# A change to a kernel

A Trainium2 kernel in Tile. Each change is traced through the code before it is run; then its result is given, and at the end why.

## The inputs

From the reference program:

~~~python
D_MODEL = 1024
BATCH = 1
SEQ = 2048
DEPTH = 1
MEM_LEN = 256
D_MIX = 2 * D_MODEL
EPS = 1e-6
ATT_HEADS = 8
ATT_KV_HEADS = 2
ATT_HEAD_DIM = 64
ATT_Q_W = ATT_HEADS * ATT_HEAD_DIM
ATT_KV_W = ATT_KV_HEADS * ATT_HEAD_DIM
WINDOW = 128
ATT_BLOCK = 128
ROPE_THETA = 500000.0
ROPE_DIM = ATT_HEAD_DIM // 4
SSD_HEADS = 16
SSD_HEAD_DIM = 64
SSD_WIDTH = SSD_HEADS * SSD_HEAD_DIM
SSD_GROUPS = 2
SSD_STATE = 128
SSD_CONV = 5
SSD_CHUNK = 128
SSD_XBC_W = SSD_WIDTH + 2 * SSD_GROUPS * SSD_STATE
SSD_DT_W = 2 * SSD_HEADS
XATT_HEADS = 4
XATT_HEAD_DIM = 128
XATT_W = XATT_HEADS * XATT_HEAD_DIM
D_FF = 4 * D_MODEL
IN_SPLITS = [ATT_Q_W, ATT_KV_W, ATT_KV_W, SSD_WIDTH, SSD_XBC_W, SSD_DT_W, XATT_W]
D_IN = ATT_Q_W + 2 * ATT_KV_W + SSD_WIDTH + SSD_XBC_W + SSD_DT_W + XATT_W
kernel_name = "hybrid_swa_ssd_memxattn_block"
_drawn_inputs = setup_inputs
def setup_inputs(seed: int = 0) -> dict:
    key = jax.random.key(seed)
    ks = jax.random.split(key, 24)
    nrm = lambda k, shape, fan_in: jax.random.normal(k, shape, jnp.float32) * (fan_in ** -0.5)
    gain = lambda k, n: 1.0 + 0.02 * jax.random.normal(k, (DEPTH, n), jnp.float32)
    dt0 = jnp.exp(jax.random.uniform(ks[10], (DEPTH, 2, SSD_HEADS), jnp.float32,
                                     minval=np.log(1e-3), maxval=np.log(1e-1)))
    dt_bias = dt0 + jnp.log(-jnp.expm1(-dt0))
    a_log = jnp.log(jax.random.uniform(ks[11], (DEPTH, 2, SSD_HEADS), jnp.float32,
                                       minval=1.0, maxval=16.0))
    return {
        "x": jax.random.normal(ks[0], (BATCH, SEQ, D_MODEL), jnp.float32),
        "mem": jax.random.normal(ks[1], (BATCH, MEM_LEN, D_MODEL), jnp.float32),
        "norm_mix_w": gain(ks[2], D_MODEL),
        "w_in": nrm(ks[3], (DEPTH, D_MODEL, D_IN), D_MODEL),
        "q_norm_w": gain(ks[4], ATT_HEAD_DIM),
        "k_norm_w": gain(ks[5], ATT_HEAD_DIM),
        "attn_sink": 0.5 * jax.random.normal(ks[6], (DEPTH, ATT_HEADS), jnp.float32),
        "conv_w": nrm(ks[7], (DEPTH, SSD_CONV, SSD_XBC_W), SSD_CONV),
        "conv_b": 0.02 * jax.random.normal(ks[8], (DEPTH, SSD_XBC_W), jnp.float32),
        "dt_bias_f": dt_bias[:, 0],
        "dt_bias_b": dt_bias[:, 1],
        "a_log_f": a_log[:, 0],
        "a_log_b": a_log[:, 1],
        "ssd_d": 1.0 + 0.1 * jax.random.normal(ks[9], (DEPTH, SSD_HEADS), jnp.float32),
        "ssd_norm_w": gain(ks[12], SSD_WIDTH),
        "mem_norm_w": gain(ks[13], D_MODEL),
        "w_mem_kv": nrm(ks[14], (DEPTH, D_MODEL, 2 * XATT_W), D_MODEL),
        "xq_norm_w": gain(ks[15], XATT_HEAD_DIM),
        "xk_norm_w": gain(ks[16], XATT_HEAD_DIM),
        "w_out": nrm(ks[17], (DEPTH, D_MIX, D_MODEL), D_MIX),
        "norm_mlp_w": gain(ks[18], D_MODEL),
        "w_mlp_up": nrm(ks[19], (DEPTH, D_MODEL, D_FF), D_MODEL),
        "w_mlp_down": nrm(ks[20], (DEPTH, D_FF, D_MODEL), D_FF),
    }
def setup_inputs(seed=0):
    import zlib
    import numpy as np
    out = dict(_drawn_inputs(seed))
    spreads = {}
    factors = {'norm_mix_w': 2.956,
     'q_norm_w': 8.0,
     'k_norm_w': 8.0,
     'attn_sink': 8.0,
     'conv_b': 2.95,
     'ssd_norm_w': 4.731,
     'mem_norm_w': 8.0,
     'xq_norm_w': 8.0,
     'xk_norm_w': 8.0,
     'norm_mlp_w': 3.536}
    for name, (base, spread) in spreads.items():
        noise = np.random.default_rng([zlib.crc32(name.encode()), seed]).standard_normal(out[name].shape)
        drawn = base * np.exp(spread * noise) if base else spread * noise
        out[name] = __import__('jax').numpy.asarray(drawn.astype(out[name].dtype))
    for name, factor in factors.items():
        out[name] = (out[name] * factor).astype(out[name].dtype)
    return out
~~~

## The kernel

This version passes the check below. Parts that the changes do not touch are left out, as marked.

~~~python
import heapq
import numpy as np
import concourse.bass as bass
import concourse.tile as tile
from concourse import mybir
from concourse.masks import make_identity
from concourse._compat import with_exitstack
F32 = mybir.dt.float32
F32R = mybir.dt.float32r
I32 = mybir.dt.int32
AF = mybir.ActivationFunctionType
ALU = mybir.AluOpType
AX = mybir.AxisListType
PSUM = bass.MemoryType.PSUM
DRAM = bass.MemoryType.DRAM
P = 128
D = 1024
T = 2048
NJ = T // P
KT = D // P
HALF = 1024
HJ = HALF // P
BLK = 512
NFF = 32
NCH = 4
ORDER = (1, 5, 6, 3, 7, 2, 4)
EPS = 1e-6
NEG = -1.0e30
NXC = 12
COLS = (("w_mix", 8), ("w_mem", 8), ("w_mlp", 8), ("w_ssd", 8), ("cw", 60), ("cb", 12), ("sd", 8), ("cos", 128), ("sin", 128))
ROWS = (("qw", 64), ("kw", 64), ("xqw", 128), ("xkw", 128), ("sink", 8), ("dtb", 32), ("al", 32))
NCOL, NROW = sum(n for _, n in COLS), sum(n for _, n in ROWS)
XST_W = 1280
CELL = 32
class View:
    def __init__(self, home, ap):
        self.home, self.ap = home, ap
        self.dtype = ap.dtype
    def __getitem__(self, k):
        return View(self.home, self.ap[k])
    def __getattr__(self, name):
        if name not in ("rearrange", "bitcast", "unsqueeze", "broadcast_to"):
            raise AttributeError(name)
        return lambda *a, **k: View(self.home, getattr(self.ap, name)(*a, **k))
    @property
    def shape(self):
        return self.ap.shape
    @property
    def psum(self):
        return isinstance(self.home, int)
# ... lines 51 to 53 left out
class Program:
    RAW = {"DVE": 130, "ACT": 250, "POOL": 105, "PE": 0, "SP": 0}
    LAT = {("PE", "ACT"): 200, ("PE", "DVE"): 200, ("PE", "POOL"): 225, ("ACT", "DVE"): 145, ("ACT", "PE"): 262,
# ... lines 57 to 72 left out
    def shape(self, n, dt):
        if (n, dt) not in self.blanks:
            self.blanks[n, dt] = self.blank.dram_tensor(f"blank{len(self.blanks)}", [P, n], dt, kind="Internal").ap()
        return self.blanks[n, dt]
    def use(self, region, n, dt, use):
# ... lines 78 to 81 left out
        def make():
            self.made[key] = self.pool.tile([P, n], dt, tag=region, name=f"{region}_{use}")
# ... lines 84 to 92 left out
    def psum(self):
        self.nvid += 1
        return View(self.nvid, self.bank0)
# ... lines 96 to 123 left out
        lo, hi = starts // cell, (starts + run - 1) // cell
# ... lines 125 to 129 left out
    def free(x):
        n = 1
        for d in (x.ap.ap if isinstance(x, View) else x.ap)[1:]:
            n *= d[1]
        return n
# ... lines 135 to 179 left out
        def dep(i, lat):
            if deps.get(i, -1) < lat:
                deps[i] = lat
# ... lines 183 to 311 left out
    def schedule(self):
        self.plan()
        order, bank, ops = self.order, self.bank, self.ops
        tiles = [self.ppool.tile([P, 512], F32, name=f"bank{b}", tag=f"bank{b}") for b in range(self.nbanks)]
        def fix(x):
            if not isinstance(x, View):
                return x
            t = tiles[bank[x.home]] if x.psum else self.made[x.home]
            ap = bass.AP(tensor=t.tensor, offset=x.ap.offset, ap=x.ap.ap)
            return ap if ap.dtype == x.dtype else ap.bitcast(x.dtype)
# ... lines 322 to 326 left out
    def __init__(self, prog, real, eng):
        self._p, self._r, self._e = prog, real, eng
    def __getattr__(self, name):
        fn = getattr(self._r, name)
        return lambda *a, **k: self._p.add(self._e, fn, name, a, k)
class Memory:
    def __init__(self, prog):
        self.prog, self.tags, self.count, self.uses, self.size = prog, {}, {}, {}, {}
    def use(self, region, dt, **tags):
        size = {t: -(-n // CELL) * CELL for t, (n, _) in tags.items()}
        total = sum(size[t] * b for t, (_, b) in tags.items())
        k = self.uses[region] = self.uses.get(region, -1) + 1
        self.size[region] = max(self.size.get(region, 0), total)
        v = self.prog.use(region, total, dt, k)
        at = 0
        for t, (_, b) in tags.items():
            self.tags[t] = (v, at, size[t], b, dt)
            self.count[t] = 0
            at += size[t] * b
    def tile(self, shape, dt, tag):
        v, at, n, k, held = self.tags[tag]
        i = self.count[tag]
        self.count[tag] += 1
        need = int(np.prod(shape[1:]))
        assert need <= n and dt == held, (tag, need, n, dt)
        at += (i % k) * n
        v = v[:shape[0], at:at + need]
        axes = "abcde"[:len(shape) - 1]
        if len(axes) > 1:
            v = v.rearrange("p (%s) -> p %s" % (" ".join(axes), " ".join(axes)), **dict(zip(axes, shape[1:])))
        return v
class Hybrid:
    def __init__(self, ctx, tc, a):
        self.ctx, self.tc, self.a = ctx, tc, a
        sb = ctx.enter_context(tc.tile_pool(name="sb", bufs=1))
        pp = ctx.enter_context(tc.tile_pool(name="pp", bufs=1, space=PSUM))
        self.nc = Program(tc, sb, pp, 8)
        self.mem = Memory(self.nc)
    def load(self, out, in_):
        return self.nc.sync.dma_start(out, in_)
    def store(self, out, in_):
        return self.nc.sync.dma_start(out, in_)
    def split(self, hi, lo, src, scale=None, pool=False):
        nc = self.nc
        if scale is None:
            nc.scalar.copy(hi, src)
            (nc.gpsimd if pool else nc.vector).tensor_tensor(lo, src, hi.bitcast(F32), ALU.subtract)
        else:
            nc.scalar.activation(hi, src, AF.Copy, scale=scale)
            nc.vector.scalar_tensor_tensor(lo, src, scale, hi.bitcast(F32), ALU.mult, ALU.subtract)
    def weights(self, pool, src, shape, pre="w", gp=False):
        nw = int(np.prod(shape))
        raw = pool.tile([P, 1024], F32, "raw" if pre == "w" else pre + "r")
        hi = pool.tile([P, 1024], F32R, pre + "h")
        lo = pool.tile([P, 1024], F32R, pre + "l")
        self.load(raw[:, :nw], src)
        self.split(hi[:, :nw], lo[:, :nw], raw[:, :nw], pool=gp)
        v = lambda t: t[:, :nw].rearrange("p (a b) -> p a b", a=shape[0])
        return v(hi), v(lo)
    def rsqrt(self, pool, v, n):
        nc = self.nc
        y = pool.tile([P, 32], F32, "nr_y")[:, :n]
        h = pool.tile([P, 32], F32, "nr_h")[:, :n]
        t = pool.tile([P, 32], F32, "nr_t")[:, :n]
        nc.vector.tensor_scalar(y.bitcast(I32), v.bitcast(I32), -0.5, 1597463007.0, ALU.mult, ALU.add)
        nc.vector.tensor_scalar(h, v, -0.5, None, ALU.mult)
        for _ in range(3):
            nc.vector.tensor_tensor(t, y, y, ALU.mult)
            nc.vector.tensor_tensor(t, t, h, ALU.mult)
            nc.vector.scalar_tensor_tensor(y, t, 1.5, y, ALU.add, ALU.mult)
        return y
    def ps(self):
        return self.nc.psum()
    def constants(self):
# ... lines 401 to 405 left out
        def c(name, shape):
            return self.mem.tile([P] + shape, F32, "c_" + name)
        self.ident = c("ident", [P])
# ... lines 409 to 424 left out
        cols, rows = c("cols", [NCOL]), c("rows", [NROW])
        self.load(cols, a["cols"])
        def cut(t, table, name, shape=None):
            at = sum(n for k, n in table[:[k for k, _ in table].index(name)])
            v = t[:, at:at + dict(table)[name]]
            return v.rearrange("p (a b) -> p a b", a=shape[0]) if shape else v
# ... lines 431 to 439 left out
        self.acs = c("acs", [NJ, 32])
# ... lines 441 to 451 left out
    def memory(self):
        m = self.mem
        m.use("small", F32, nr_y=(32, 3), nr_h=(32, 3), nr_t=(32, 3), nr_v=(32, 3), xmx=(32, 2), xsm=(32, 2),
              amx=(32, 3), ang=(32, 3), asm=(32, 3), aes=(32, 3), rm=(32, 1), s2=(32, 2))
    def memory1(self):
        m = self.mem
        for i, (h, l) in enumerate((("X0", "X1"), ("X2", "X3"))):
            m.use(h, F32R, **{f"xh{k}": (1024, 1) for k in range(4 * i, 4 * i + 4)})
            m.use(l, F32R, **{f"xl{k}": (1024, 1) for k in range(4 * i, 4 * i + 4)})
        m.use("W0", F32R, wh=(1024, 4))
        m.use("W1", F32R, wl=(1024, 4))
        m.use("A0", F32R, kmh=(1024, 1), kml=(1024, 1), xqh=(512, 1), xql=(512, 1), kt=(512, 1), ko=(512, 1))
        m.use("A1", F32R, qt=(1024, 1), qs=(1024, 1), mh=(512, 2), ml=(512, 2))
        m.use("B", F32, pre=(1030, 2), cacc=(1026, 2), stg=(1024, 2), tm=(512, 3), bbt=(256, 2))
        m.use("Z", F32, raw=(1024, 2), rrow=(1024, 1), vd=(160, 1), kk=(128, 1), rp_u=(128, 1))
        m.use("C", F32, state=(1024, 2), vm=(1024, 1), rp_w=(128, 1))
    def memory2(self):
# ... lines 469 to 472 left out
        m.use("Z", F32, zwr=(1024, 1), zraw=(512, 2), zrow=(512, 1), zt=(512, 2))
        m.use("A1", F32R, mv=(1024, 1), sr=(P, 1), sel=(P, 3), qs=(512, 2), kw=(768, 2))
        m.use("X2", F32, xb=(1536, 2), y=(512, 2))
        m.use("X3", F32, ap=(1536, 2), ysq=(512, 1), ao=(256, 2))
# ... lines 477 to 480 left out
    def memory3(self):
        m = self.mem
        for i, (h, l) in enumerate((("X0", "X1"), ("A0", "A1"), ("X2", "X3"), ("W0", "W1"))):
            m.use(h, F32R, **{f"woh{i}": (1024, 4)})
            m.use(l, F32R, **{f"wol{i}": (1024, 4)})
        m.use("Z", F32, raw=(1024, 3))
        m.use("B", F32, row=(1024, 4), xn=(1024, 3), ar=(512, 2))
        m.use("C", F32, mb=(512, 6))
        m.use("E", F32R, ms=(1024, 3))
        m.use("late", F32R, ah=(512, 4), al=(512, 4))
# ... lines 491 to 505 left out
    def scratch(self):
        dp = self.ctx.enter_context(self.tc.tile_pool(name="dram", bufs=1, space=DRAM))
        d = lambda name, shape, dt=F32: dp.tile(shape, dt, name=name, tag=name)
        self.r_d = d("r_d", [T])
        self.xbc_d = d("xbc_d", [NJ, P, NXC, P])
        self.xst_d = d("xst_d", [NJ, P, XST_W])
        self.v_d = d("v_d", [NJ, P, P])
        self.k_d = d("k_d", [P, 4, T])
        self.q_d = d("q_d", [NJ, P, 8 * P])
        self.row_d = d("row_d", [2, NJ, 2, 2, 8, 2, P])
        self.erow_d = d("erow_d", [NJ, 2, 2, 8, P])
        self.pb_d = d("pb_d", [NJ, P, D])
        self.z_d = d("z_d", [NJ, P, 8, P])
        self.mix_d = d("mix_d", [NJ, P, 16, P])
        self.x1_d = d("x1_d", [T, D])
        self.xc_d = d("xc_d", [2, 8, 2, 4, P, BLK])
    def bcast(self, ap, shape):
        return ap.unsqueeze(2).broadcast_to(shape)
    def over(self, ap, n):
        return ap.unsqueeze(1).broadcast_to([P, n, ap.shape[1]])
    def head_norm(self, pool, ps, nh, hd, r, w, out):
        nc = self.nc
        v3 = lambda t: t.rearrange("p (h d) -> p h d", h=nh)
        sq = pool.tile([P, 512], F32, "tm")[:, :nh * hd]
        nc.scalar.activation(sq, ps, AF.Square, scale=r)
        v = pool.tile([P, 16], F32, "nr_v")[:, :nh]
        nc.vector.reduce_sum(v, v3(sq), axis=AX.X)
        nc.vector.tensor_scalar(v, v, 1.0 / hd, EPS, ALU.mult, ALU.add)
        rs = self.rsqrt(pool, v, nh)
        nc.vector.tensor_scalar(rs, rs, r, None, ALU.mult)
        nc.vector.tensor_tensor(v3(out), v3(ps), self.over(w, nh), ALU.mult)
        nc.gpsimd.tensor_tensor(v3(out), v3(out), self.bcast(rs, [P, nh, hd]), ALU.mult)
    def rope(self, pool, t, nh, j):
        nc = self.nc
        tv = t.rearrange("p (h d) -> p h d", h=nh)
        pair = tv[:, :, 0:16].rearrange("p h (b e) -> p h b e", b=2)
        u = pool.tile([P, 8, 2, 8], F32, "rp_u")[:, :nh]
        w = pool.tile([P, 8, 2, 8], F32, "rp_w")[:, :nh]
        full = lambda x: x.unsqueeze(1).unsqueeze(1).broadcast_to([P, nh, 2, 8])
        nc.gpsimd.tensor_tensor(u, pair, full(self.cos[:, j, :]), ALU.mult)
        nc.gpsimd.tensor_tensor(w, pair, full(self.sin[:, j, :]), ALU.mult)
        nc.gpsimd.tensor_tensor(tv[:, :, 0:8], u[:, :, 0, :], w[:, :, 1, :], ALU.subtract)
        nc.gpsimd.tensor_tensor(tv[:, :, 8:16], u[:, :, 1, :], w[:, :, 0, :], ALU.add)
    def mm3(self, out, sh, sl, mh, ml, first, last):
        mm = self.nc.tensor.matmul
        mm(out, sh, mh, start=first, stop=False)
        mm(out, sh, ml, start=False, stop=False)
        mm(out, sl, mh, start=False, stop=last)
    def mem_kv(self, pool):
        nc, a = self.nc, self.a
        rm = self.mem.tile([P, 2], F32, "rm")
        for m in range(2):
            raw = pool.tile([P, 1024], F32, "stg")
            self.load(raw, a["mem"][m * P:(m + 1) * P, :])
            nc.scalar.activation(raw, raw, AF.Square, accum_out=rm[:, m:m + 1])
        nc.vector.tensor_scalar(rm, rm, 1.0 / D, EPS, ALU.mult, ALU.add)
        nc.vector.tensor_copy(rm, self.rsqrt(pool, rm, 2))
        self.kmh = pool.tile([P, 4, 256], F32R, "kmh")
        self.kml = pool.tile([P, 4, 256], F32R, "kml")
        self.vm = pool.tile([P, 2, 512], F32, "vm")
        ps = [[self.ps() for _ in range(2)] for _ in range(2)]
        for g in range(4):
            raw = pool.tile([P, BLK], F32, "stg")
            self.load(raw, a["mem_T"][g // 2][:, (g % 2) * BLK:(g % 2 + 1) * BLK])
            mh = pool.tile([P, BLK], F32R, "mh")
            ml = pool.tile([P, BLK], F32R, "ml")
            for kk in range(2):
                s = slice(kk * 256, (kk + 1) * 256)
                self.split(mh[:, s], ml[:, s], raw[:, s], self.w_mem[:, g * 2 + kk:g * 2 + kk + 1])
            for half in range(2):
                wh, wl = self.weights(pool, a["w_mem"][half, g], (2, 512))
# ... lines 577 to 581 left out
        for half in range(2):
            for m in range(2):
# ... lines 584 to 586 left out
                km = pool.tile([P, 512], F32, "tm")
# ... lines 588 to 593 left out
    def kv_products(self, pool, t0, tts, w, ps):
# ... lines 595 to 600 left out
        for k in range(KT):
# ... lines 602 to 605 left out
            if len(self.xh) <= k:
                raw = pool.tile([P, 1024], F32, rings[k])
                self.load(raw, a["xT"][k, :, t0:t0 + HALF])
                h = pool.tile([P, 1024], F32R, f"xh{k}")
                l = pool.tile([P, 1024], F32R, f"xl{k}")
# ... lines 611 to 616 left out
    def kv_park(self, pool, ps, tts):
        buf = pool.tile([P, D], F32, "state")
        for i, tt in enumerate(tts):
            v = buf[:, i * 288:(i + 1) * 288]
            self.nc.scalar.copy(v, ps[tt][:, :288])
            ps[tt] = v
    def x_square(self, pool, j):
        ring = "raw" if j < HJ else ("pre", "pre", "stg", "stg", "raw", "raw", "pre", "pre")[j - HJ]
        raw = pool.tile([P, 1024], F32, ring)
        self.load(raw, self.a["x"][j * P:(j + 1) * P, :])
        self.nc.scalar.activation(raw, raw, AF.Square, accum_out=self.r1[:, j:j + 1])
    def x_stats(self, pool, t0):
# ... lines 629 to 633 left out
        self.r_row = pool.tile([P, HALF], F32, "rrow")
        diag = pool.tile([P, HALF], F32, "vm" if t0 else "stg")
# ... lines 636 to 643 left out
    def xbc_col(self, pool, t0, c, w=None):
# ... lines 645 to 647 left out
        pre = pool.tile([P, 1030], F32, "pre")
# ... lines 649 to 669 left out
        acc = pool.tile([P, 1026], F32, "cacc")[:, :n]
# ... lines 671 to 688 left out
        st = pool.tile([P, 1024], F32, "stg")
# ... lines 690 to 698 left out
    def mid_tile(self, pool):
        nc = self.nc
        for b in range(2):
            src = pool.tile([P, 640], F32, "pre")
            self.load(src.rearrange("p (c t) -> p c t", c=5), self.xbc_d[HJ][:, b * 5:b * 5 + 5, :])
            dst = pool.tile([P, 640], F32, "stg")
            for c0, c1 in ((0, 4), (4, 5)):
                pt = self.ps()
                for c in range(c0, c1):
                    nc.tensor.transpose(pt[:, (c - c0) * P:(c - c0 + 1) * P], src[:, c * P:(c + 1) * P], self.ident)
                nc.scalar.copy(dst[:, c0 * P:c1 * P], pt[:, :(c1 - c0) * P])
            self.store(self.xst_d[HJ][:, b * 640:(b + 1) * 640], dst)
    def tm_weights(self, pool, src, ngroups, per, width, w):
        for g in range(ngroups):
            n = min(per, KT - g * per)
            wh, wl = self.weights(pool, src[g][:, :n * width], (n, width), gp=True)
            w += [(wh[:, i, :], wl[:, i, :]) for i in range(n)]
    def tm_product(self, ps, tt, w):
        s = slice(tt * P, (tt + 1) * P)
        for k in range(KT):
            self.mm3(ps, self.xh[k][:, s], self.xl[k][:, s], w[k][0], w[k][1], k == 0, k == KT - 1)
    def kvdt_tile(self, pool, t0, tt, ps):
# ... lines 721 to 723 left out
        vd = pool.tile([P, 160], F32, "vd")
        nc.scalar.activation(vd, ps[:, 128:288], AF.Copy, scale=r)
        self.store(self.v_d[j], vd[:, 0:P])
        nc.vector.tensor_tensor(self.dt[:, j, :], vd[:, P:160], self.dtb, ALU.add)
        kk = pool.tile([P, P], F32, "kk")
        self.head_norm(pool, ps[:, 0:P], 2, 64, r, self.kw, kk)
        self.rope(pool, kk, 2, j)
        kt = pool.tile([P, 2, 2, 2, 64], F32R, "kt")
        k3 = kk.rearrange("p (g d) -> p g d", g=2)
        for u in range(2):
            nc.scalar.copy(kt[:, :, 0, u, :], k3)
        for u in range(2):
            nc.vector.tensor_tensor(kt[:, :, 1, u, :], k3, kt[:, :, 0, 0, :].bitcast(F32), ALU.subtract)
        pt = self.ps()
        ktv = kt.bitcast(F32).rearrange("p g h u d -> p (g h) (u d)")
        for i in range(4):
            nc.tensor.transpose(pt[:, i * P:(i + 1) * P], ktv[:, i, :], self.ident)
        ko = pool.tile([P, 4, P], F32R, "ko")
        nc.scalar.copy(ko, pt.rearrange("p (i t) -> p i t", i=4))
        self.store(self.k_d[:, :, j * P:(j + 1) * P], ko.bitcast(F32))
    def dt_half(self, pool, t0):
        nc = self.nc
# ... lines 746 to 748 left out
        buf = pool.tile([P, 1024], F32, "stg")
# ... lines 750 to 764 left out
        pv = ps.rearrange("p (x j h) -> p x j h", x=2, j=HJ)
        acs = self.acs[:, js, :]
        for d, tri in ((0, self.triU), (1, self.triL)):
            nc.tensor.matmul(pv[:, 0, :, d * 16:d * 16 + 16], tri, e[:, :, d * 16:d * 16 + 16], start=True, stop=True)
        nc.tensor.matmul(pv[:, 1], self.ones, e, start=True, stop=True)
        nc.vector.tensor_copy(acs, pv[:, 0])
        nc.vector.tensor_tensor(q, pv[:, 1], acs, ALU.subtract)
        nc.scalar.activation(q, q, AF.Exp)
        nc.vector.tensor_tensor(self.wst[:, js, :], q, x, ALU.mult)
        nc.scalar.activation(self.dec[:, js, :], pv[:, 1], AF.Exp)
        nc.vector.tensor_scalar(p, x, 1e-37, None, ALU.max)
        nc.scalar.activation(p, p, AF.Ln)
        nc.vector.tensor_tensor(s, acs, p, ALU.subtract)
        for b in range(2):
            ab = acs[:, b * 4:b * 4 + 4, :].rearrange("p j (d g c u) -> p j d g c u", d=2, g=2, u=2)
            jj = slice(j0 + b * 4, j0 + b * 4 + 4)
            heads = [pool.tile([P, 4, 2, 2, 8], F32, "tm") for _ in range(2)]
            by_pair = pool.tile([P, 4, 2, 2, 2, 4], F32, "tm")
            for g in range(2):
                for v, t in zip((acs, s), heads):
                    nc.vector.tensor_copy(t[:, :, g], v[:, b * 4:b * 4 + 4, :].rearrange("p j (d g h) -> p j d g h", d=2, g=2)[:, :, :, g])
                for u in range(2):
                    nc.vector.tensor_copy(by_pair[:, :, g, u], ab[:, :, :, g, :, u])
            pt, pe = self.ps(), self.ps()
            for n, t in enumerate(heads):
                nc.tensor.transpose(pt[:, n * P:(n + 1) * P], t.rearrange("p j g d h -> p (j g d h)"), self.ident)
            nc.tensor.transpose(pe[:, :P], by_pair.rearrange("p j g u d c -> p (j g u d c)"), self.ident)
            hi, lo = pool.tile([P, 2 * P], F32R, "xqh"), pool.tile([P, 2 * P], F32R, "xql")
            er = pool.tile([P, P], F32, "tm")
            self.split(hi, lo, pt[:, :2 * P])
            nc.scalar.activation(er, pe[:, :P], AF.Exp)
            for i, t in enumerate((hi, lo)):
                for n in range(2):
                    self.store(self.row_d[n, jj, :, :, :, i, :].rearrange("j g d h t -> (j g d h) t"),
                               t[:, n * P:(n + 1) * P].bitcast(F32))
            self.store(self.erow_d[jj].rearrange("j g u x t -> (j g u x) t"), er)
    def q_tile(self, pool, t0, tt, w):
        nc = self.nc
        j = t0 // P + tt
        ps = self.ps()
        self.tm_product(ps, tt, w)
        q = pool.tile([P, 512], F32, "tm")
        self.head_norm(pool, ps, 8, 64, self.r1[:, j:j + 1], self.qw, q)
        self.rope(pool, q, 8, j)
        qt = pool.tile([P, 1024], F32R, "qt")
        qv = qt.rearrange("p (h x d) -> p h x d", h=8, x=2)
        q3 = q.rearrange("p (h d) -> p h d", h=8)
        self.split(qv[:, :, 0, :], qv[:, :, 1, :], q3)
        qs = pool.tile([P, 1024], F32R, "qs")
        for b in range(2):
            pt = self.ps()
            for i in range(4):
                h = b * 4 + i
                nc.tensor.transpose(pt[:, i * P:(i + 1) * P], qt[:, h * P:(h + 1) * P].bitcast(F32), self.ident)
            nc.scalar.copy(qs[:, b * BLK:(b + 1) * BLK], pt)
        self.store(self.q_d[j], qs.bitcast(F32))
    def xattn_tile(self, pool, t0, tt, w):
        nc = self.nc
# ... lines 823 to 826 left out
        q = pool.tile([P, 512], F32, "tm")
        self.head_norm(pool, ps, 4, P, self.r1[:, j:j + 1], self.xqw, q)
        pt = self.ps()
        for h in range(4):
            nc.tensor.transpose(pt[:, h * P:(h + 1) * P], q[:, h * P:(h + 1) * P], self.ident)
        qh = pool.tile([P, 512], F32R, "xqh")
        ql = pool.tile([P, 512], F32R, "xql")
        self.split(qh, ql, pt)
        mx = self.mem.tile([P, 4], F32, "xmx")
        sm = self.mem.tile([P, 4], F32, "xsm")
        pr = pool.tile([P, 1024], F32, "pre")
        for b in range(2):
            s2 = self.ps()
            for i in range(2):
                h = b * 2 + i
                s = slice(h * P, (h + 1) * P)
                self.mm3(s2[:, i * 256:(i + 1) * 256], qh[:, s], ql[:, s], self.kmh[:, h, :], self.kml[:, h, :],
                         True, True)
            nc.vector.reduce_max(mx[:, b * 2:b * 2 + 2], s2.rearrange("p (h m) -> p h m", h=2), axis=AX.X)
            nc.vector.tensor_scalar(mx[:, b * 2:b * 2 + 2], mx[:, b * 2:b * 2 + 2], -sc, None, ALU.mult)
# ... lines 847 to 853 left out
        pT = pool.tile([P, 1024], F32, "cacc")
        for m in range(2):
            pt = self.ps()
            for h in range(4):
                nc.tensor.transpose(pt[:, h * P:(h + 1) * P], pr[:, h * 256 + m * P:h * 256 + (m + 1) * P], self.ident)
            nc.scalar.copy(pT[:, m * 512:(m + 1) * 512], pt)
        po = self.ps()
        for h in range(4):
# ... lines 862 to 864 left out
        xo = pool.tile([P, 512], F32, "tm")
        nc.scalar.copy(xo, po)
        self.store(self.mix_d[j][:, 4:8, :], xo.rearrange("p (h t) -> p h t", h=4))
    def state_step(self, pool, j, d, xs, bt, tag):
        nc = self.nc
        hs = slice(d * 16, d * 16 + 16)
        xw = pool.tile([P, 1024], F32, tag)
        v3 = lambda t: t.rearrange("p (h d) -> p h d", d=64)
        nc.gpsimd.tensor_tensor(v3(xw), v3(xs), self.bcast(self.wst[:, j, hs], [P, 16, 64]), ALU.mult)
        new = pool.tile([P, D], F32, "state")
# ... lines 875 to 881 left out
    def back_chunk(self, pool, j):
        if j:
            xs = pool.tile([P, 1024], F32, "stg")
            self.load(xs, self.xst_d[j][:, 0:1024])
            bt = pool.tile([P, 256], F32, "bbt")
            self.load(bt, self.xst_d[j][:, 1024:1280])
        if j < NJ - 1:
            self.store(self.pb_d[j], self.sb)
        if j:
            self.state_step(pool, j, 1, xs, bt, "stg")
    def stage1(self):
# ... lines 893 to 897 left out
        self.sb = pool.tile([P, D], F32, "state")
# ... lines 899 to 941 left out
    def z_block(self, pool, b):
        nc, a = self.nc, self.a
        self.zxh, self.zxl = [], []
        for k in range(KT):
            raw = pool.tile([P, BLK], F32, "zraw")
            self.load(raw, a["xT"][k, :, b * BLK:(b + 1) * BLK])
            h = pool.tile([P, BLK], F32R, "zxh")
            l = pool.tile([P, BLK], F32R, "zxl")
# ... lines 950 to 952 left out
        self.z_row = pool.tile([P, BLK], F32, "zrow")
        self.load(self.z_row, self.r_d[b * BLK:(b + 1) * BLK].rearrange("(o n) -> o n", o=1).broadcast_to([P, BLK]))
    def z_first(self, pool):
        self.zxh, self.zxl = [h[:, :BLK] for h in self.xh], [l[:, :BLK] for l in self.xl]
        self.z_row = self.r_row[:, :BLK]
        for c in range(8):
            self.z_col(pool, 0, c, self.z_weights(pool, c, "w"), "tm")
    def z_weights(self, pool, c, pre="zw"):
        return self.weights(pool, self.a["w_z"][c], (KT, P), pre)
    def z_col(self, pool, b, c, w, out="zt"):
# ... lines 963 to 971 left out
        zt = pool.tile([P, BLK], F32, out)
        nc.vector.scalar_tensor_tensor(zt, ps, 0.5, row, ALU.mult, ALU.mult)
        self.store(self.z_d[b * 4:b * 4 + 4, :, c, :].rearrange("j p t -> p j t"), zt.rearrange("p (j t) -> p j t", j=4))
    def att_load(self, pool, j, kv):
        lo, hi = max(j - 1, 0), min(j + 1, NJ - 1)
        n = hi - lo + 1
        qs = pool.tile([P, 4, P], F32R, "qs")
        self.load(qs.bitcast(F32).rearrange("p h t -> p (h t)"), self.q_d[j][:, kv * BLK:(kv + 1) * BLK])
        kk = pool.tile([P, 2, 3 * P], F32R, "kw")
        self.load(kk[:, :, :n * P].bitcast(F32), self.k_d[:, kv * 2:kv * 2 + 2, lo * P:(hi + 1) * P])
        vv = pool.tile([P, 3, 64], F32, "vw")
        self.load(vv[:, :n, :], self.v_d[lo:hi + 1, :, kv * 64:kv * 64 + 64].rearrange("j t c -> t j c"))
        return n, lo - j + 1, qs, kk, vv
    def att_unit(self, pool, j, kv):
# ... lines 986 to 988 left out
        pr = pool.tile([P, 4, 3 * P], F32, "ap")[:, :, :w]
        mx = self.mem.tile([P, 4], F32, "amx")
        ng = self.mem.tile([P, 4], F32, "ang")
        sm = self.mem.tile([P, 4], F32, "asm")
        es = self.mem.tile([P, 4], F32, "aes")
        sk = self.sink[:, kv * 4:kv * 4 + 4]
        mask = self.mask[:, m0 * P:m0 * P + w]
        for i in range(4):
            ps = self.ps()[:, :w]
            nc.tensor.matmul(ps, qs[:, i, :], kk[:, 0, :w], start=True, stop=False)
            nc.tensor.matmul(ps, qs[:, i, :], kk[:, 1, :w], start=False, stop=True)
            nc.vector.tensor_tensor_reduce(pr[:, i, :], ps, mask, 1.0, NEG, ALU.add, ALU.max, mx[:, i:i + 1])
        nc.vector.tensor_tensor(mx, mx, sk, ALU.max)
        nc.vector.tensor_scalar(ng, mx, -1.0, None, ALU.mult)
        nc.vector.tensor_tensor(es, sk, mx, ALU.subtract)
        nc.scalar.activation(es, es, AF.Exp)
        for i in range(4):
# ... lines 1006 to 1010 left out
        pT = pool.tile([P, 3, 512], F32, "apT")
        for blk in range(n):
            pt = self.ps()
            for i in range(4):
                o = (i % 2) * 2 + i // 2
                nc.tensor.transpose(pt[:, o * P:(o + 1) * P], pr[:, i, blk * P:(blk + 1) * P], self.ident)
            nc.scalar.copy(pT[:, blk, :], pt)
        po = self.ps()
        for half in range(2):
# ... lines 1020 to 1022 left out
        ao = pool.tile([P, 256], F32, "ao")
        nc.scalar.copy(ao, po[:, :256])
        self.store(self.mix_d[j][:, kv * 2:kv * 2 + 2, :], ao.rearrange("p (c t) -> p c t", c=2))
    def ssd_load(self, pool, j):
        xb = pool.tile([P, NXC, P], F32, "xb")
        self.load(xb, self.xbc_d[j])
        xs = pool.tile([P, XST_W], F32, "xs")
        self.load(xs, self.xst_d[j])
        pb = pool.tile([P, D], F32, "pb")
        if j < NJ - 1:
            self.load(pb, self.pb_d[j])
        zj = pool.tile([P, 8, P], F32, "zj")
        self.load(zj, self.z_d[j])
        return xb, xs, pb, zj
    def ssd_unit(self, pool, j, g, ld):
        nc = self.nc
        if g == 0:
            ld.append(self.ssd_load(pool, j))
        hf = slice(g * 8, g * 8 + 8)
        t = lambda tag, n=1024: pool.tile([P, n], F32, tag)
        mv, sr = self.mv, self.sr
        for d in range(2):
            o = 64 * g + 32 * d
            self.load(mv[o:o + 2].bitcast(F32).rearrange("p (h t) -> p h t", h=8), self.row_d[0, j, g, d].rearrange("h l t -> l h t"))
            self.load(sr[o + 2:o + 18].bitcast(F32), self.row_d[1, j, g, d].rearrange("h l t -> (h l) t"))
        ee = t("ee")
        for u in range(2):
            self.load(ee[u * 64:u * 64 + 64], self.erow_d[j, g, u].rearrange("(o x) t -> o (x t)", o=1).broadcast_to([64, 1024]))
        ef, eb = ee[:, :BLK], ee[:, BLK:]
        xb, xs, pb, zj = ld[0]
        zg = zj[:, g * 4:g * 4 + 4, :].rearrange("p c t -> p (c t)")
# ... lines 1054 to 1057 left out
        pc = self.ps()
        nc.tensor.matmul(pc[:, :P], bT, cT, start=True, stop=True)
        fr, bk = t("fr"), t("bk")
        q4 = lambda x: x.rearrange("p (h l) -> p h l", h=4)
        ident, *masks = self.sel
        for q in range(2):
            s = slice(q * BLK, (q + 1) * BLK)
            for d, to in ((0, fr), (1, bk)):
                pp = self.ps()
                o = 64 * g + 32 * d
                nc.tensor.matmul(pp, sr[o:o + 18], mv[o:o + 18, s], start=True, stop=False)
                nc.tensor.matmul(pp, ident, self.over(masks[d], 4), start=False, stop=True)
                nc.scalar.activation(to[:, s], pp, AF.Exp)
            nc.gpsimd.tensor_tensor(fr[:, s], fr[:, s], bk[:, s], ALU.add)
            nc.vector.tensor_tensor(q4(fr[:, s]), q4(fr[:, s]), self.over(pc[:, :P], 4), ALU.mult)
        xw = t("xw", 512)
        v3 = lambda x: x.rearrange("p (h d) -> p h d", d=64)
        gs = slice(g * BLK, (g + 1) * BLK)
        nc.gpsimd.tensor_tensor(v3(xw), v3(xs[:, gs]), self.bcast(self.wst[:, j, hf], [P, 8, 64]), ALU.mult)
# ... lines 1077 to 1079 left out
        for c in range(4):
            o = slice(c * P, (c + 1) * P)
            i = slice(g * BLK + c * P, g * BLK + (c + 1) * P)
            if j:
                nc.tensor.matmul(pf[:, o], st[:, o], cT, start=True, stop=True)
            if j < NJ - 1:
                nc.tensor.matmul(pq[:, o], pb[:, i], cT, start=True, stop=True)
        pd = self.ps()
        for h in range(8):
            u, c = h % 2, h // 2
            nc.tensor.matmul(pd[u * 64:u * 64 + 64, c * P:(c + 1) * P], xs[:, g * BLK + h * 64:g * BLK + h * 64 + 64],
                             fr[:, h * P:(h + 1) * P], start=True, stop=True)
        pn = self.ps()
        if j < NJ - 1:
            nc.tensor.matmul(pn, xs[:, 1024 + g * P:1024 + (g + 1) * P], xw, start=True, stop=True)
        if j:
            nc.vector.tensor_tensor(ef, ef, pf, ALU.mult)
        if j < NJ - 1:
            nc.vector.tensor_tensor(eb, eb, pq, ALU.mult)
            new = pool.tile([P, BLK], F32, f"sf{g}")
            nc.gpsimd.tensor_tensor(v3(new), v3(st), self.bcast(self.dec[:, j, hf], [P, 8, 64]), ALU.mult)
            nc.vector.tensor_tensor(new, new, pn, ALU.add)
            self.sf[g] = new
        if 0 < j < NJ - 1:
            nc.gpsimd.tensor_tensor(ef, ef, eb, ALU.add)
        y = t("y", 512)
# ... lines 1106 to 1115 left out
        nc.gpsimd.tensor_tensor(sq[:, :P], sq[:, :P], sq[:, P:256], ALU.add)
        self.store(self.mix_d[j][:, 8 + g * 4:12 + g * 4, :], y3)
        pg = self.ps()
        nc.tensor.matmul(pg[:, 0:1], sq[:, :P], self.ones[:, 0:1], start=True, stop=True)
        nc.vector.tensor_copy(self.ssg[:, j, g:g + 1], pg[:, 0:1])
    def stage2(self):
# ... lines 1122 to 1124 left out
        self.mv, self.sr = pool.tile([P, 1024], F32R, "mv"), pool.tile([P, P], F32R, "sr")
        for t, raw, o in ((self.sr, pool.tile([P, P], F32, "cu"), 1024), (self.mv, pool.tile([P, 1024], F32, "fr"), 0)):
            self.load(raw, self.a["pick"][:, o:o + raw.shape[1]])
            nc.scalar.copy(t, raw)
        self.sel = [pool.tile([P, P], F32R, "sel") for _ in range(3)]
        for t, src in zip(self.sel, (self.ident, self.mask[:, :P], self.mask[:, 2 * P:])):
            nc.scalar.copy(t, src)
        self.sf = []
        for g in range(2):
            st = pool.tile([P, BLK], F32, f"sf{g}")
# ... lines 1135 to 1151 left out
    def out_weights(self, pool, k):
        raw = pool.tile([P, D], F32, "raw")
        hi = pool.tile([P, D], F32R, f"woh{k // 4}")
        lo = pool.tile([P, D], F32R, f"wol{k // 4}")
        self.load(raw, self.a["w_out"][k])
        self.split(hi, lo, raw, self.w_ssd[:, k - 8:k - 7] if k >= 8 else None)
        return hi, lo
    def out_pair(self, pool, tts, w, later):
# ... lines 1160 to 1162 left out
        for tt in tts:
            t = pool.tile([P, D], F32, "row")
            self.load(t, self.a["x"][tt * P:(tt + 1) * P, :])
            acc.append(t)
        for grp in range(4):
            a = []
            for tt in tts:
                raw = pool.tile([P, BLK], F32, "ar")
                hi = pool.tile([P, BLK], F32R, "ah")
                lo = pool.tile([P, BLK], F32R, "al")
# ... lines 1173 to 1203 left out
    def mid(self, pool, h, i, tts, acc):
        nc = self.nc
        s2 = self.mem.tile([P, 2], F32, "s2")
        xn = []
        for n, tt in enumerate(tts):
            self.store(self.x1_d[tt * P:(tt + 1) * P, :], acc[n])
            t = pool.tile([P, D], F32, "xn")
# ... lines 1211 to 1217 left out
        for kh in range(2):
            for n in range(2):
# ... lines 1220 to 1223 left out
                blk[kh, n] = pool.tile([P, BLK], F32, "mb")
# ... lines 1225 to 1227 left out
        tmp = [pool.tile([P, BLK], F32, "mb")]
        for m in ORDER:
            src = self.right(m, blk, tmp).rearrange("p (a k t) -> p a k t", a=2, k=2)
            st = pool.tile([P, 2, 2, 2, P], F32R, "ms")
# ... lines 1232 to 1286 left out
    def hilo(self, pool, src, tag):
        hi = pool.tile([P, 1024], F32R, tag + "h")
        lo = pool.tile([P, 1024], F32R, tag + "l")
        self.split(hi, lo, src)
        return hi, lo
    def weight_side(self, pool, w, side):
        raw, s = {}, {}
        order = ((0, 0), (1, 0), (1, 1), (0, 1)) if side == self.left else ((0, 0), (0, 1), (1, 1), (1, 0))
        for n, ij in enumerate(order):
            for p in range(2):
                t = pool.tile([P, 1024], F32, "wr0" if n < 2 else "wr1")
                self.load(t, w[ij[0], ij[1], p])
                raw.setdefault(p, {})[ij] = t
        for p in range(2):
            s[p] = [pool.tile([P, 1024], F32, "ws")]
        return lambda m, p: self.hilo(pool, side(m, raw[p], s[p]), "w")
    def mlp_up(self, pool, h, c):
        nc = self.nc
        u = {ij: pool.tile([P, 4, BLK], F32, f"u{n // 2}") for n, ij in enumerate(((0, 0), (1, 1), (0, 1), (1, 0)))}
        make = self.weight_side(pool, self.a["w_up"][c], self.left)
        def left(m, p):
            return [t.rearrange("p (f k m) -> p f k m", f=4, k=2) for t in make(m, p)]
        def right(m, p):
            x = pool.tile([P, 4, 2, 2, P], F32R, f"xr{p}")
            self.load(x.bitcast(F32).rearrange("p i h k t -> p i (h k t)"), self.xc_d[h, m, p].rearrange("i p c -> p i c"))
            return [[x[:, :, l, k, :] for k in range(2)] for l in range(2)]
        def evac(m, t, ps):
            to = {1: (0, 0), 2: (0, 0), 5: (1, 1), 7: (1, 1), 6: (0, 1), 3: (0, 1), 4: (1, 0)}[m]
            v = u[to][:, t, :]
            if m in (1, 5, 6):
                nc.scalar.copy(v, ps)
                return
            if m == 4:
                nc.scalar.activation(v, ps, AF.Relu)
            else:
                nc.vector.tensor_tensor(v, v, ps, ALU.add)
                nc.scalar.activation(v, v, AF.Relu)
            nc.scalar.activation(v, v, AF.Square)
        self.seven(left, right, evac)
        return u
    def mlp_down(self, pool, h, c, u, acc, out):
        nc = self.nc
        make = self.weight_side(pool, self.a["w_down"][c], self.right)
        s = [[pool.tile([P, 1024], F32, "us")] for _ in range(2)]
        a = [{(j, i): u[i, j].rearrange("p f t -> p (f t)")[:, p * 1024:(p + 1) * 1024] for i in range(2) for j in range(2)}
             for p in range(2)]
        def left(m, p):
            return [t.rearrange("p (k t m) -> p t k m", k=2, t=4) for t in self.hilo(pool, self.left(m, a[p], s[p]), "u")]
        def right(m, p):
            return [[t[:, k * BLK:(k + 1) * BLK] for k in range(2)] for t in make(m, p)]
        def evac(m, t, ps):
            i, j = {1: (0, 0), 2: (0, 0), 5: (1, 1), 7: (1, 1), 6: (0, 1), 3: (0, 1), 4: (1, 0)}[m]
            o = acc[i * 4 + t][:, j * BLK:(j + 1) * BLK]
            nc.vector.tensor_tensor(o, o, ps, ALU.add)
            if c == NCH - 1 and m in (2, 3, 7, 4):
                r = h * HALF + (i * 4 + t) * P
                self.store(out[r:r + P, j * BLK:(j + 1) * BLK], o)
        self.seven(left, right, evac)
    def stage3(self, out):
# ... lines 1346 to 1357 left out
        for _ in later:
            pass
        self.memory4()
        for h in range(2):
            acc = []
            for tt in range(HJ):
                t = pool.tile([P, D], F32, "acc")
# ... lines 1365 to 1370 left out
def hybrid_kernel(ctx, tc, a, out):
    k = Hybrid(ctx, tc, a)
    k.scratch()
    k.memory()
    k.stage1()
    k.stage2()
    k.stage3(out)
    k.nc.schedule()
def kernel(**inputs):
    import concourse.bacc as bacc
    from concourse.bass_utils import run_bass_kernel_spmd
    nc = bacc.Bacc("TRN2", target_bir_lowering=False, num_devices=1, dynamic_dma_scratch_size=1024)
    arrays, a = {}, {}
    for name, v in layouts(inputs).items():
        arrays[f"in_{name}_dram"] = v
        a[name] = nc.dram_tensor(f"in_{name}_dram", v.shape, mybir.dt.from_np(v.dtype), kind="ExternalInput").ap()
    out = nc.dram_tensor("out_0_dram", (T, D), F32, kind="ExternalOutput").ap()
# ... lines 1388 to 1391 left out
def layouts(inp):
# ... lines 1393 to 1399 left out
    o["mem_T"] = c(mem.T.reshape(2, 4, P, 256).transpose(0, 2, 1, 3)).reshape(2, P, 1024)
    rows = [f[n][0] for n in ("q_norm_w", "k_norm_w", "xq_norm_w", "xk_norm_w", "attn_sink", "dt_bias_f", "dt_bias_b",
                              "a_log_f", "a_log_b")]
    o["rows"] = np.concatenate(rows)
    w = f["w_in"][0]
    cols = np.cumsum([0, 512, 128, 128, 1024, 1536, 32, 512])
    sec = [w[:, cols[i]:cols[i + 1]] for i in range(7)]
    def stationary(m):
        n = m.shape[1] // P
        return c(m.reshape(KT, P, n, P).transpose(2, 1, 0, 3)).reshape(n, P, KT * P)
    def moving(m, per):
        k, n = m.shape[0] // P, m.shape[1]
        g = -(-k // per)
        z = np.zeros((g * per, P, n), m.dtype)
        z[:k] = m.reshape(k, P, n)
        return c(z.reshape(g, per, P, n).transpose(0, 2, 1, 3)).reshape(g, P, per * n)
# ... lines 1416 to 1425 left out
    o["w_up"] = c(up.transpose(4, 5, 0, 1, 3, 6, 2, 7)).reshape(NCH, 2, 2, 2, P, 1024)
    down = f["w_mlp_down"][0].reshape(NCH, 2, 2, 2, P, 2, BLK)
    o["w_down"] = c(down.transpose(0, 1, 5, 2, 4, 3, 6)).reshape(NCH, 2, 2, 2, P, 1024)
    pick = np.zeros((4, 32, 1024 + P), np.float32)
    pick[:, :2, 1024:] = 1.0
    for h in range(8):
        pick[:, 2 + 2 * h:4 + 2 * h, h * P:(h + 1) * P] = -1.0
    o["pick"] = pick.reshape(P, 1024 + P)
    inv = np.power(np.float32(500000.0), -np.arange(0, 16, 2, dtype=np.float32) / np.float32(16))
    ang = (np.arange(T, dtype=np.float32)[:, None] * inv[None, :].astype(np.float32)).astype(np.float32)
    tab = lambda t: c(t.astype(np.float32).reshape(NJ, P, 8).transpose(1, 0, 2))
    cols = [f[n][0].reshape(8, P).T for n in ("norm_mix_w", "mem_norm_w", "norm_mlp_w", "ssd_norm_w")]
    cols += [f["conv_w"][0].T.reshape(NXC, P, 5).transpose(1, 0, 2), f["conv_b"][0].reshape(NXC, P).T,
# ... lines 1439 to 1442 left out
~~~

## The check

Each version is built for the chip and then run in the instruction-level simulator with its race detector on. The run must end, and the outputs must be finite and agree with the reference within bounds. A version can fail by a data race, a semaphore race, a deadlock, NaN or inf, wrong values, a read of memory that it has not written, or a refusal by the build. The simulator fills memory that was never written with NaN and refuses most reads of bytes that still belong to an earlier tile. Tile gives a tile its slot at its first write; tiles of one tag take their slots in the order in which the code first writes them, while other ready work may be reordered; a deadlock over slots is found when the kernel is built.

## Change 1, to the kernel above

~~~diff
--- before.py
+++ after.py
@@ -512,7 +512,8 @@
         self.v_d = d("v_d", [NJ, P, P])
         self.k_d = d("k_d", [P, 4, T])
         self.q_d = d("q_d", [NJ, P, 8 * P])
-        self.row_d = d("row_d", [2, NJ, 2, 2, 8, 2, P])
+        self.row_d = d("row_d", [NJ, 2, 2, 8, 2, P])
+        self.srow_d = d("srow_d", [NJ, 2, 2, 8, 3, P])
         self.erow_d = d("erow_d", [NJ, 2, 2, 8, P])
         self.pb_d = d("pb_d", [NJ, P, D])
         self.z_d = d("z_d", [NJ, P, 8, P])
@@ -775,28 +776,32 @@
         nc.vector.tensor_scalar(p, x, 1e-37, None, ALU.max)
         nc.scalar.activation(p, p, AF.Ln)
         nc.vector.tensor_tensor(s, acs, p, ALU.subtract)
+        nc.vector.tensor_tensor(e, acs, s, ALU.subtract)
+        nc.vector.tensor_tensor(e, e, p, ALU.subtract)
         for b in range(2):
             ab = acs[:, b * 4:b * 4 + 4, :].rearrange("p j (d g c u) -> p j d g c u", d=2, g=2, u=2)
             jj = slice(j0 + b * 4, j0 + b * 4 + 4)
-            heads = [pool.tile([P, 4, 2, 2, 8], F32, "tm") for _ in range(2)]
+            heads = pool.tile([P, 3, P], F32, "tm")
             by_pair = pool.tile([P, 4, 2, 2, 2, 4], F32, "tm")
             for g in range(2):
-                for v, t in zip((acs, s), heads):
+                for n, v in enumerate((acs, s, e)):
+                    t = heads[:, n, :].rearrange("p (j g d h) -> p j g d h", j=4, g=2, d=2)
                     nc.vector.tensor_copy(t[:, :, g], v[:, b * 4:b * 4 + 4, :].rearrange("p j (d g h) -> p j d g h", d=2, g=2)[:, :, :, g])
                 for u in range(2):
                     nc.vector.tensor_copy(by_pair[:, :, g, u], ab[:, :, :, g, :, u])
             pt, pe = self.ps(), self.ps()
-            for n, t in enumerate(heads):
-                nc.tensor.transpose(pt[:, n * P:(n + 1) * P], t.rearrange("p j g d h -> p (j g d h)"), self.ident)
+            for n in range(3):
+                nc.tensor.transpose(pt[:, n * P:(n + 1) * P], heads[:, n, :], self.ident)
             nc.tensor.transpose(pe[:, :P], by_pair.rearrange("p j g u d c -> p (j g u d c)"), self.ident)
-            hi, lo = pool.tile([P, 2 * P], F32R, "xqh"), pool.tile([P, 2 * P], F32R, "xql")
+            hi, lo = pool.tile([P, 3 * P], F32R, "xqh"), pool.tile([P, 2 * P], F32R, "xql")
             er = pool.tile([P, P], F32, "tm")
-            self.split(hi, lo, pt[:, :2 * P])
+            nc.scalar.copy(hi, pt[:, :3 * P])
+            nc.vector.tensor_tensor(lo, pt[:, :2 * P], hi[:, :2 * P].bitcast(F32), ALU.subtract)
             nc.scalar.activation(er, pe[:, :P], AF.Exp)
-            for i, t in enumerate((hi, lo)):
-                for n in range(2):
-                    self.store(self.row_d[n, jj, :, :, :, i, :].rearrange("j g d h t -> (j g d h) t"),
-                               t[:, n * P:(n + 1) * P].bitcast(F32))
+            rows = lambda t, i: t[jj, :, :, :, i, :].rearrange("j g d h t -> (j g d h) t")
+            for at, n, t in ((self.row_d, 0, hi[:, :P]), (self.row_d, 1, lo[:, :P]), (self.srow_d, 0, hi[:, P:2 * P]),
+                             (self.srow_d, 1, lo[:, P:]), (self.srow_d, 2, hi[:, 2 * P:])):
+                self.store(rows(at, n), t.bitcast(F32))
             self.store(self.erow_d[jj].rearrange("j g u x t -> (j g u x) t"), er)
     def q_tile(self, pool, t0, tt, w):
         nc = self.nc
@@ -1043,8 +1048,8 @@
         mv, sr = self.mv, self.sr
         for d in range(2):
             o = 64 * g + 32 * d
-            self.load(mv[o:o + 2].bitcast(F32).rearrange("p (h t) -> p h t", h=8), self.row_d[0, j, g, d].rearrange("h l t -> l h t"))
-            self.load(sr[o + 2:o + 18].bitcast(F32), self.row_d[1, j, g, d].rearrange("h l t -> (h l) t"))
+            self.load(mv[o:o + 2].bitcast(F32).rearrange("p (h t) -> p h t", h=8), self.row_d[j, g, d].rearrange("h l t -> l h t"))
+            self.load(sr[o + 2:o + 26].bitcast(F32), self.srow_d[j, g, d].rearrange("h l t -> (h l) t"))
         ee = t("ee")
         for u in range(2):
             self.load(ee[u * 64:u * 64 + 64], self.erow_d[j, g, u].rearrange("(o x) t -> o (x t)", o=1).broadcast_to([64, 1024]))
@@ -1065,7 +1070,7 @@
             for d, to in ((0, fr), (1, bk)):
                 pp = self.ps()
                 o = 64 * g + 32 * d
-                nc.tensor.matmul(pp, sr[o:o + 18], mv[o:o + 18, s], start=True, stop=False)
+                nc.tensor.matmul(pp, sr[o:o + 26], mv[o:o + 26, s], start=True, stop=False)
                 nc.tensor.matmul(pp, ident, self.over(masks[d], 4), start=False, stop=True)
                 nc.scalar.activation(to[:, s], pp, AF.Exp)
             nc.gpsimd.tensor_tensor(fr[:, s], fr[:, s], bk[:, s], ALU.add)
@@ -1429,7 +1434,7 @@
     pick = np.zeros((4, 32, 1024 + P), np.float32)
     pick[:, :2, 1024:] = 1.0
     for h in range(8):
-        pick[:, 2 + 2 * h:4 + 2 * h, h * P:(h + 1) * P] = -1.0
+        pick[:, 2 + 3 * h:5 + 3 * h, h * P:(h + 1) * P] = -1.0
     o["pick"] = pick.reshape(P, 1024 + P)
     inv = np.power(np.float32(500000.0), -np.arange(0, 16, 2, dtype=np.float32) / np.float32(16))
     ang = (np.arange(T, dtype=np.float32)[:, None] * inv[None, :].astype(np.float32)).astype(np.float32)
~~~

### Trace

1. Hunks, in order. (a) `scratch`: `row_d` loses its leading axis of 2 and becomes [NJ,2,2,8,2,P]; a new DRAM tile `srow_d` is [NJ,2,2,8,3,P]. (b) `dt_half`: two new DVE instructions write `e`; `heads` becomes one "tm" tile [P,3,P]; three head transposes go into `pt`; `hi` grows to 384 columns of "xqh"; `split` is written out as ACT copy plus DVE subtract; five stores per `b` instead of four. (c) `ssd_unit` loads: `mv` from `row_d[j, g, d]`, `sr[o+2:o+26]` from `srow_d`. (d) The matmul contracts 26 partitions instead of 18. (e) `pick` puts -1 in rows 2+3h to 4+3h.

2. Capacity. `Memory.tile` asserts `need <= n`. "tm" is (512, 3): `heads` needs 3·128 = 384. "xqh" is (512, 1) and F32R: 384. "xql" is (512, 1): 256. All fit, and no `m.use` line changes, so SBUF does not grow. The new DRAM tile holds 16·2·2·8·3·128·4 bytes, 3 MiB, small for HBM.

3. "tm" rotation. Before, one trip of `b` took two heads, `by_pair` and `er`: four tiles on three slots, `er` landing on the first head. Now it takes `heads`, `by_pair`, `er`: three tiles on three different slots, whatever the count modulo 3 is. The next trip's `heads` takes the slot of this trip's `heads`, last read by the transposes. The order between them comes from `add` and `cells`, partly left out; the accesses are ordinary views of the same home and go through the same recorder. Nothing printed keeps a "tm" tile alive across three later ones here.

4. Overwriting `e`. Its last printed readers are the tri matmuls and `nc.tensor.matmul(pv[:, 1], self.ones, e, ...)`. The new write stands after these in program order. Does anything force DVE to follow PE? `s` needs `acs`, written by `tensor_copy(acs, pv[:, 0])`, which reads only what the tri matmuls wrote. But `q` reads `pv[:, 1]`, hence follows the ones matmul, and is on the same DVE ahead of `s` as written; the recorder also sees the write-after-read on `e` itself. No later printed line needs the old `e`.

5. Could `e` share bytes with `s` or `p`? If `e` were `s`, the result would be ruined. `buf` has 1024 columns; each of the names is 8·32 = 256 wide, giving four places. Five names are used: x, e, p, q, s. Lines 746 to 748 and 750 to 764 are left out, so the cut is unseen. `kvdt_tile` writes the raw values in `self.dt[:, j, :]`, so x can live there and leave exactly four places for e, p, q, s. No printed line shows an overlap. This remains a residual doubt, not a finding.

6. The arithmetic of `e`. s = fl(acs - p). Then e = fl(acs - s) - p, which is the rounding error of s: acs - p ≈ s + e. The sign matters: the exponent wanted is acs_t - (acs_l - ln x_l), so -(s + e) is right, and all three rows get -1. Where |p| > |acs|, the first difference may itself round, but the error stays about one ulp. `p` is bounded by `max(x, 1e-37)` before Ln, so `e` is finite. Both instructions read SBUF fp32 only, legal for DVE. The second reads what the first wrote on the same engine; the Trainium skill says the DRAIN does not make that safe without a semaphore. The read-after-write on `e` is visible to the dependency tracking, as is the older `q`-then-`wst` chain.

7. Building `heads`. `heads[:, n, :]` is [P,128]; rearranged with j=4, g=2, d=2 it leaves h=8. `t[:, :, g]` is [P,4,2,8]. The source for b=1 is `v[:, 4:8, :]`, split (d g h) with h=8, then index g gives [P,4,2,8]. Equal. For n = 0, 1, 2 and g = 0, 1 every one of 384 columns is written before the transposes.

8. PSUM. `pt` takes transposes at columns 0, 128, 256, ending at 384 of 512: one bank. Does a later transpose spoil an earlier one by clearing bits? The skill page on PSUM says only bits are cleared and nothing accumulates in packed transposes. `pt[:, :3*P]` is fully written when ACT copies it. `lo` reads `pt[:, :256]` on DVE after `hi`, since it takes `hi` as an operand; so ACT and DVE do not meet in that bank. DVE has one PSUM and one SBUF input, legal.

9. Stores. After transposition the partition is (j g d h), 4·2·2·8 = 128. `t[jj, :, :, :, i, :]` has six indices for six axes. Row steps: `row_d` 256 elements, `srow_d` 384, uniform through h, d, g, j, so the grouping merges. Sources: hi[:, :128] and lo[:, :128] are acs; hi[:, 128:256] and lo[:, 128:256] are s; hi[:, 256:384] is e. `n` and `t` are rebound but `rows` uses its arguments. `jj` is evaluated at once. b=0 of the first half writes j 0..3, b=1 of the second writes 12..15: all of both tensors get written.

10. Loads. `row_d[j, g, d]` is [8,2,128], turned to l h t: [2,8,128], matching `mv[o:o+2]`. `srow_d[j, g, d]` is [8,3,128], giving 24 rows, matching `sr[o+2:o+26]`. Largest o = 96, end 122. No index of the old form `row_d[0, ...]` remains in printed code; lines 1054 to 1057 are left out. The order of store before load through DRAM uses the recorder for `srow_d` as for any scratch tile.

11. Matmul. Row 2+3h+i of `sr` holds part i of head h. `pick` for h=0 fills rows 2..4, h=3 rows 11..13, h=7 rows 23..25: ends at 26, below 32. The `mv` columns of head h are h·128.., so only its three rows count. Rows 0, 1 of `sr` are ones. Nothing between 0 and 26 is unwritten: `stage2` fills all of `mv` and `sr` from `pick`. Start partitions 0, 32, 64, 96 with 26 rows stay inside one row group; output is 512 columns, one bank. The `ident` matmul that follows is unchanged.

12. Is rounding `e` once to F32R enough? It is an ulp-sized correction, so losing its low bits is harmless; the `s` hi/lo pair is as before. The result is at least as accurate.

13. Weighing. No printed line yields a fault. The riskiest new access is the write of `e` in `buf`; the ones matmul before `q` and the tracked operand close its ordering, while its placement apart from `s` rests on unseen lines. The 24-row `sr` load is closed by `pick` rows 23..25 for h=7 and by the five stores. The forecast is a pass.

Verdict before the run: it passes the check (chance of passing: 88 in 100).

### Result

The version passed the check. It also gave the right result on a Trainium2 chip.

## Why change 1 passed

A near version produced NaN or inf:

~~~text
NonfiniteError: dt.float32@bank7_84_set:[[512, 128], [1, 512]]_acted has 2240 nonfinite elements, 3.41796875%
~~~

From that version to this one:

~~~diff
--- before.py
+++ after.py
@@ -782,14 +782,15 @@
             ab = acs[:, b * 4:b * 4 + 4, :].rearrange("p j (d g c u) -> p j d g c u", d=2, g=2, u=2)
             jj = slice(j0 + b * 4, j0 + b * 4 + 4)
-            heads = [pool.tile([P, 4, 2, 2, 8], F32, "tm") for _ in range(3)]
+            heads = pool.tile([P, 3, P], F32, "tm")
             by_pair = pool.tile([P, 4, 2, 2, 2, 4], F32, "tm")
             for g in range(2):
-                for v, t in zip((acs, s, e), heads):
+                for n, v in enumerate((acs, s, e)):
+                    t = heads[:, n, :].rearrange("p (j g d h) -> p j g d h", j=4, g=2, d=2)
                     nc.vector.tensor_copy(t[:, :, g], v[:, b * 4:b * 4 + 4, :].rearrange("p j (d g h) -> p j d g h", d=2, g=2)[:, :, :, g])
                 for u in range(2):
                     nc.vector.tensor_copy(by_pair[:, :, g, u], ab[:, :, :, g, :, u])
             pt, pe = self.ps(), self.ps()
-            for n, t in enumerate(heads):
-                nc.tensor.transpose(pt[:, n * P:(n + 1) * P], t.rearrange("p j g d h -> p (j g d h)"), self.ident)
+            for n in range(3):
+                nc.tensor.transpose(pt[:, n * P:(n + 1) * P], heads[:, n, :], self.ident)
             nc.tensor.transpose(pe[:, :P], by_pair.rearrange("p j g u d c -> p (j g u d c)"), self.ident)
             hi, lo = pool.tile([P, 3 * P], F32R, "xqh"), pool.tile([P, 2 * P], F32R, "xql")
~~~

`Memory.tile` hands out plain views at `at += (i % k) * n`. A fourth request of a three-deep tag gets the first request's bytes, and no slot release guards them. "tm" is `(512, 3)`.

The near version asks for three heads and then `by_pair`, so `by_pair` is the first head, which holds `acs`. For each `g`, the copies fill 16 columns per `j` of that head. The `by_pair` copies then overwrite the same 16, in the order u, d, c instead of d, h. The transpose of the first head therefore takes each row of `acs` from `by_pair`, mostly for another head or direction, while `s` and `e` stay in place. The subtraction in the exponent no longer pairs like with like, and a large positive difference can overflow `Exp`.

The message fits: 2240 of 128·512 = 65536 elements is 3.41796875 %, on an activation result of a full bank. The likely instruction is `nc.scalar.activation(to[:, s], pp, AF.Exp)`; the message does not name it.

In this version `heads = pool.tile([P, 3, P], F32, "tm")` puts all three in one slot of 384 of its 512 columns. `heads`, `by_pair` and `er` then take three different slots. The deciding rule comes from the kernel's own `Memory.tile`.

The trace in hindsight. The forecast was right. Step 3 decided it: `heads`, `by_pair` and `er` land on three different slots. It did not say that three separate heads would have put `by_pair` on a live one.

One step is false. Step 2 says `srow_d` "holds 16·2·2·8·3·128·4 bytes, 3 MiB"; the product is 786,432 bytes, 768 KiB.

Step 5 rested on left-out lines and a guess that `x` lives in `self.dt`; the pass settles that `e` does not destroy `s` or `p` in a way the check sees. Steps 3 and 4 leaned on the partly left out recorder for order; the agreement of the outputs with the reference speaks for that order in this schedule.

To carry over. When a change adds a tile to a tag of a ring that hands out views by request count modulo depth, count the requests between a tile's request and its last read, since a wrap onto live bytes gives wrong data in program order and no wait prevents it.
